# A change to a kernel

A Trainium2 kernel in raw Bass. Each change is traced through the code before it is run; then its result is given, and at the end why.

## The inputs

From the reference program:

~~~python
D_MODEL = 1024
BATCH = 1
SEQ = 256
DEPTH = 1
RNN_WIDTH = 1024
RNN_BLOCKS = 16
RNN_BLOCK_DIM = RNN_WIDTH // RNN_BLOCKS
CONV_WIDTH = 4
LRU_C = 8.0
N_HEADS = 8
HEAD_DIM = 128
ATTN_WIDTH = N_HEADS * HEAD_DIM
ROPE_DIM = HEAD_DIM // 4
ROPE_THETA = 500000.0
MOBA_BLOCK = 256
MOBA_TOPK = 3
Q_CHUNK = 256
N_EXPERTS = 32
TOP_K = 4
D_EXPERT = 1024
SWIGLU_LIMIT = 7.0
SWIGLU_ALPHA = 1.702
EXPERT_ROWS = 256
EPS = 1e-6
NEG = -1e30
kernel_name = 'hybrid_rglru_moba_moe'
_drawn_inputs = setup_inputs
def setup_inputs(seed: int = 0) -> dict:
    key = jax.random.key(seed)
    ks = jax.random.split(key, 21)
    f32 = jnp.float32
    def nrm(k, shape, scale):
        return jax.random.normal(k, shape, f32) * scale
    in_cols = 2 * RNN_WIDTH + 3 * ATTN_WIDTH + 2 * D_MODEL
    u = jax.random.uniform(ks[9], (DEPTH, RNN_WIDTH), f32, minval=0.9, maxval=0.999)
    s_lam = u ** (1.0 / LRU_C)
    return {
        'x': nrm(ks[0], (BATCH, SEQ, D_MODEL), 1.0),
        'norm_mix_g': 1.0 + nrm(ks[1], (DEPTH, D_MODEL), 0.02),
        'w_in': nrm(ks[2], (DEPTH, D_MODEL, in_cols), D_MODEL ** -0.5),
        'conv_w': nrm(ks[3], (DEPTH, CONV_WIDTH, RNN_WIDTH), CONV_WIDTH ** -0.5),
        'conv_b': nrm(ks[4], (DEPTH, RNN_WIDTH), 0.01),
        'lru_wx': nrm(ks[5], (DEPTH, RNN_BLOCKS, RNN_BLOCK_DIM, RNN_BLOCK_DIM), RNN_BLOCK_DIM ** -0.5),
        'lru_bx': nrm(ks[6], (DEPTH, RNN_WIDTH), 0.01),
        'lru_wa': nrm(ks[7], (DEPTH, RNN_BLOCKS, RNN_BLOCK_DIM, RNN_BLOCK_DIM), RNN_BLOCK_DIM ** -0.5),
        'lru_ba': nrm(ks[8], (DEPTH, RNN_WIDTH), 0.01),
        'lru_a_param': jnp.log(s_lam) - jnp.log1p(-s_lam),
        'w_proj_rnn': nrm(ks[10], (DEPTH, RNN_WIDTH, D_MODEL), RNN_WIDTH ** -0.5),
        'w_proj_attn': nrm(ks[11], (DEPTH, ATTN_WIDTH, D_MODEL), ATTN_WIDTH ** -0.5),
        'w_out': nrm(ks[12], (DEPTH, D_MODEL, D_MODEL), D_MODEL ** -0.5),
        'norm_ffn_g': 1.0 + nrm(ks[13], (DEPTH, D_MODEL), 0.02),
        'router_w': nrm(ks[14], (DEPTH, D_MODEL, N_EXPERTS), D_MODEL ** -0.5),
        'router_b': nrm(ks[15], (DEPTH, N_EXPERTS), 0.01),
        'expert_w_gu': nrm(ks[16], (DEPTH, N_EXPERTS, D_MODEL, 2 * D_EXPERT), D_MODEL ** -0.5),
        'expert_b_gu': nrm(ks[17], (DEPTH, N_EXPERTS, 2 * D_EXPERT), 0.01),
        'expert_w_down': nrm(ks[18], (DEPTH, N_EXPERTS, D_EXPERT, D_MODEL), D_EXPERT ** -0.5),
        'expert_b_down': nrm(ks[19], (DEPTH, N_EXPERTS, D_MODEL), 0.01),
        'norm_final_g': 1.0 + nrm(ks[20], (D_MODEL,), 0.02),
    }
def setup_inputs(seed=0):
    import zlib
    import numpy as np
    out = dict(_drawn_inputs(seed))
    spreads = {}
    factors = {'lru_bx': 21.683,
     'lru_ba': 34.255,
     'expert_b_gu': 8.0,
     'expert_b_down': 8.0,
     'norm_final_g': 8.727,
     'router_b': 2.706}
    for name, (base, spread) in spreads.items():
        noise = np.random.default_rng([zlib.crc32(name.encode()), seed]).standard_normal(out[name].shape)
        drawn = base * np.exp(spread * noise) if base else spread * noise
        out[name] = __import__('jax').numpy.asarray(drawn.astype(out[name].dtype))
    for name, factor in factors.items():
        out[name] = (out[name] * factor).astype(out[name].dtype)
    return out
~~~

## The kernel

This version passes the check below. Parts that the changes do not touch are left out, as marked.

~~~python
from contextlib import ExitStack
import numpy as np
import concourse.bass as bass
from concourse import mybir
D = 1024
T = 256
P = 128
KT = D // P
TT = T // P
H = 8
N_E = 32
TOP_K = 4
# ... lines 13 to 15 left out
HALF = D // 2
# ... lines 17 to 24 left out
LAND = 2
# ... lines 26 to 30 left out
PIECES = 4
# ... lines 32 to 40 left out
def program(nc, x, vecs, rope, w_in, lru_wx, lru_wa, w_proj_rnn, w_proj_attn, w_out,
# ... lines 42 to 47 left out
    with ctx:
        def sb(name, shape, dt=f32):
            return ctx.enter_context(nc.sbuf_tensor(name, shape, dt))
        def sem(name):
            return ctx.enter_context(nc.semaphore(name))
# ... lines 53 to 57 left out
        land = [at(f"land{i}", 16 * i, [P, KT, 512]) for i in range(LAND)]
        w_hi = at("w_hi", 32, [P, PIECES, KT, P], f32r)
        w_lo = at("w_lo", 48, [P, PIECES, KT, P], f32r)
        w_hi_rows = at("w_hi_rows", 32, [P, PIECES, 2, 512], f32r)
        w_lo_rows = at("w_lo_rows", 48, [P, PIECES, 2, 512], f32r)
# ... lines 63 to 71 left out
        x_both = at("x_both", 112, [P, 2, KT, T], f32r)
        x_hi, x_lo = x_both[:, 0], x_both[:, 1]
# ... lines 74 to 87 left out
        dn = [at(f"dn{r}", kb, [P, DN_RUN, D]) for r, kb in enumerate((64, 80, 203))]
# ... lines 89 to 92 left out
        g1, l1, act_s = (at(n, 168 + 2 * i, [P, 512]) for i, n in enumerate(("g1", "l1", "act_s")))
# ... lines 94 to 104 left out
        part = [at(f"part{i}", kb, [P, TT, D], bf16) for i, kb in enumerate((160, 164, 192))]
# ... lines 106 to 126 left out
        stat = sb("stat", [P, 72])
        ss, rstd = stat[:, 0:2], stat[:, 2:4]
        ss2, rstd2 = stat[:, 4:6], stat[:, 6:8]
        ss3, rstd3 = stat[:, 8:10], stat[:, 10:12]
        negm, gsum, rsum = stat[:, 12:14], stat[:, 14:16], stat[:, 16:18]
        mx = stat[:, 18:22].rearrange("p (b t) -> p b t", b=2)
        sm = stat[:, 22:26].rearrange("p (b t) -> p b t", b=2)
        gate_sum = stat[:, 22:25]
        cmax = stat[0:1, 26:27]
        spare = stat[:, 27:28]
        eps = stat[:, 28:29]
        cneg, cpos = stat[:, 32:40], stat[:, 40:48]
        spu = stat[:, 48:56]
        sp2 = stat[:, 56:64]
        gcol = stat[:, 68:70]
        ss2p = stat[:, 64:68].rearrange("p (t n) -> p t n", t=TT)
        cnt_i = sb("cnt_i", [1, 1], i32)
        ps = ctx.enter_context(nc.psum_tensor("ps", [P, 8, 512], f32))
        hn_rows = hn[:, :, :].rearrange("q t (k p) -> q t k p", k=KT)
        x_rows = x_sb[:, :, :].rearrange("q t (p k) -> q t k p", k=KT)
        def by_rows(t, run=DN_RUN):
            return t.rearrange("q (j p) -> q j p", j=run)
        def by_columns(t, run=DN_RUN):
# ... lines 150 to 159 stand in the diff
        rest_landed = sem("rest_landed")
        (vec_landed, rope_landed, wx_landed, wa_landed, b4_landed, rw_landed, rbb_landed,
         bdn_landed, gfin_landed, out_landed) = (sem(n + "_landed") for n in (
             "vec", "rope", "wx", "wa", "b4", "rw", "rbb", "bdn", "gfin", "out"))
        rot_landed = [sem("rotq_landed"), sem("rotk_landed")]
        consts_ready, pool_step = sem("consts_ready"), sem("pool_step")
        iota_ready, zrow_ready, identb_ready = sem("iota_ready"), sem("zrow_ready"), sem("identb_ready")
        bias_ready, dve_step = sem("bias_ready"), sem("dve_step")
        ss_ready, var_ready, sd_ready, xs_ready = (sem(n) for n in ("ss_ready", "var_ready", "sd_ready", "xs_ready"))
        xT_filled, xT_ready = sem("xT_filled"), sem("xT_ready")
        xT_hi = sem("xT_hi")
        absap_ready, expap_ready, cc_ready = sem("absap_ready"), sem("expap_ready"), sem("cc_ready")
        xc_ready, rope_done = sem("xc_ready"), sem("rope_done")
        gates_filled, gates_read, tanh_done, a_ready = (sem(n) for n in (
            "gates_filled", "gates_read", "tanh_done", "a_ready"))
        zsig_ready, sxc_ready, a2_ready, m2_ready, mult_ready, gelu_ready, hg_ready, hghi_ready, hglo_ready = (
            sem(n) for n in ("zsig_ready", "sxc_ready", "a2_ready", "m2_ready", "mult_ready", "gelu_ready",
                             "hg_ready", "hghi_ready", "hglo_ready"))
        s_filled, negmax_ready, p_exp, p_ready = (sem(n) for n in (
            "s_filled", "negmax_ready", "p_exp", "p_ready"))
        pT_filled, pT_ready, o_filled, ohi_ready, o_ready = (sem(n) for n in (
            "pT_filled", "pT_ready", "o_filled", "ohi_ready", "o_ready"))
        mixr_done, mixsum_ready, mixT_filled, mixhi_ready, mix_ready = (sem(n) for n in (
# ... lines 183 to 193 left out
        gates_ready, count_ready, gT_filled, gT_ready = (sem(n) for n in (
            "gates_ready", "count_ready", "gT_filled", "gT_ready"))
        sel_ready, gathered, xg_ready = sem("sel_ready"), sem("gathered"), sem("xg_ready")
        gfin_filled, gfin_ready = sem("gfin_filled"), sem("gfin_ready")
        gu_used, dn_used, gu_read = sem("gu_used"), sem("dn_used"), sem("gu_read")
        gu_row_used = sem("gu_row_used")
        wT_filled, wT_ready, glu_ready, sig_ready, t_ready, act_ready = (sem(n) for n in (
            "wT_filled", "wT_ready", "glu_ready", "sig_ready", "t_ready", "act_ready"))
        actT_filled, actT_ready = sem("actT_filled"), sem("actT_ready")
        yhi_ready, ylo_ready = sem("yhi_ready"), sem("ylo_ready")
        added, held = sem("added"), sem("held")
        roots_loaded = sem("roots_loaded")
        last_landed = [sem(f"last_landed{i}") for i in range(len(LAST_ROWS))]
        moe_done, ss3_ready, sd3_ready, fin_ready = (sem(n) for n in (
            "moe_done", "ss3_ready", "sd3_ready", "fin_ready"))
        w_gu_rows = w_gu.rearrange("l e k n -> (l e k) n")
        w_dn_rows = w_down.rearrange("l e k n -> (l e k) n")
        def most_rows(eng):
            eng.wait_ge(count_ready, 1)
            return eng.value_load(cnt_i[0:1, 0:1], min_val=0, max_val=T)
        def overflow_passes(eng, most, body):
            with eng.If(most > SLOTS):
# ... lines 216 to 222 stand in the diff
                return land[u % LAND][:, 2 * p:2 * p + 2, :]
            return land[u % LAND][:, :, p * P:(p + 1) * P]
        def split_to(q, hi):
            p = q % PIECES
            if by_row(q):
                return (w_hi_rows if hi else w_lo_rows)[:, p]
            return (w_hi if hi else w_lo)[:, p]
        block = ctx.enter_context(nc.Block())
        @block.sync
        def _(sp):
            for t in range(TT):
                sp.dma_start(x_sb[:, t, :], x[0, t * P:(t + 1) * P, :]).then_inc(x_landed[t], 16)
            blocks = [w_in[0, :, D * m + c:D * m + c + 512] for m in (0, 2, 3, 1, 4, 5, 6) for c in (0, 512)]
            for w in (w_proj_rnn, w_proj_attn, w_out):
                blocks += [w[0, :, 0:512], w[0, :, 512:1024]]
            def load_early(e, m):
                par = e % 2
                src = w_gu_rows[e * D:(e + 1) * D, :].rearrange("(p k) n -> p k n", p=P)
                sp.dma_start(gu[par][m // 2][:, m % 2 * 2:m % 2 * 2 + 2, :], src[:, 2 * m:2 * m + 2, :]).then_inc(
                    early_landed[par][m], 16)
            def load_gu(row, par, wait):
                src = w_gu_rows[ds(row, D), :].rearrange("(p k) n -> p k n", p=P)
                for m in range(2):
                    wait(2 * m + 1)
                    sp.dma_start(gu[par][m][:, :, :], src[:, GU_RUN * m:GU_RUN * m + GU_RUN, :]).then_inc(
                        gu_landed[par][m], 16)
            def load_half(row, h, room):
                src = w_dn_rows[ds(row + h * HALF, HALF), :].rearrange("(p j) n -> p j n", p=P)
                sp.dma_start(dn[room][:, :, :], src).then_inc(dn_landed[room], 16)
# ... lines 252 to 255 left out
            def load_whole(row, used):
                sp.wait_ge(dn_used, used)
                sp.dma_start(dn_whole[:, :, :], w_dn_rows[ds(row, D), :].rearrange("(p j) n -> p j n", p=P)).then_inc(
                    whole_landed, 16)
            def load_rows_early(e, m, r):
                par = e % 2
                src = w_gu_rows[e * D:(e + 1) * D, :].rearrange("(p k) n -> p k n", p=P)
                sp.dma_start(gu[par][m // 2][:, m % 2 * 2 + r:m % 2 * 2 + r + 1, :],
                             src[:, 2 * m + r:2 * m + r + 1, :]).then_inc(early_landed[par][m], 16)
            def load_ring(j):
                sp.wait_ge(dn_used, j - 2)
                load_half(j // 2 * D, j % 2, j % 3)
            def swap_rope(i, z):
                sp.wait_ge(summed, 8 + 4 * i)
                for half in range(2):
                    sp.dma_start(rot[i][16 * half:16 * half + 16, :, :],
                                 z[16 * (1 - half):16 * (1 - half) + 16, :, :]).then_inc(rot_landed[i], 16)
            for u, src in enumerate(blocks):
                if u == 6:
                    swap_rope(0, z_q)
                if u == 8:
                    swap_rope(1, z_k)
                if u >= LAND:
# ... lines 279 to 288 stand in the diff
                    for q in range(4):
                        sp.dma_start(b4[32 * q:32 * q + 32, :], b_gu[0, :, q * HALF:(q + 1) * HALF]).then_inc(
                            b4_landed, 16)
                    for n, (w, landed) in enumerate(((lru_wx, wx_landed), (lru_wa, wa_landed))):
                        for odd in range(2):
                            src = w[0].rearrange("(j o) i k -> o i j k", o=2)[odd]
                            c = 64 * (n ^ odd)
                            sp.dma_start(w_gates[64 * odd:64 * odd + 64, :, c:c + 64], src).then_inc(landed, 16)
                    sp.dma_start(cos_t[:, :], rope[0]).then_inc(rope_landed, 16)
                    sp.dma_start(sin_t[:, :], rope[1]).then_inc(rope_landed, 16)
                    sp.dma_start(rw[:, :, :], router_w[0].rearrange("(k p) e -> p k e", p=P)).then_inc(rw_landed, 16)
                    sp.dma_start(rbb[:, :], router_b[0:1, :].to_broadcast([P, N_E])).then_inc(rbb_landed, 16)
                if u == 17:
                    sp.wait_ge(hglo_ready, 1)
                    load_rows_early(1, 2, 1)
                    sp.wait_ge(filled, 29)
                    for q in range(4):
                        sp.dma_start(bdn4[32 * q:32 * q + 32, :], b_down[0, :, (q % 2) * HALF:(q % 2 + 1) * HALF]
                                     ).then_inc(bdn_landed, 16)
                if u == 4:
                    load_half(D, 0, 2)
                if u == 13:
                    sp.wait_ge(hg_ready, 1)
# ... lines 312 to 317 left out
                if u == 16:
                    sp.wait_ge(filled, 28)
                    load_early(1, 1)
            sp.wait_ge(filled, 36)
# ... lines 322 to 324 left out
            for m in range(2):
                sp.wait_ge(lo_ready, 76 + 4 * m)
                load_early(0, m)
            for r in range(2):
                sp.wait_ge(filled, 39 + r)
# ... lines 330 to 376 left out
            src = w_dn_rows[E * D + HALF:E * D + D, :].rearrange("(p j) n -> p j n", p=P)
            for r, landed in enumerate((dn_landed[1], rest_landed)):
                sp.dma_start(dn[1][:, 2 * r:2 * r + 2, :], src[:, 2 * r:2 * r + 2, :]).then_inc(landed, 16)
            most = most_rows(sp)
            src = [w_dn_rows[(N_E - 1) * D + h * HALF:(N_E - 1) * D + (h + 1) * HALF, :].rearrange(
                "(p j) n -> p j n", p=P) for h in range(2)]
            for i, (h, a, b) in enumerate(LAST_ROWS):
                sp.wait_ge(gu_used, 4 * (N_E - 2) + 1 + h)
                sp.dma_start(dn_last[h][:, a:b, :], src[h][:, a:b, :]).then_inc(last_landed[i], 16)
# ... lines 386 to 400 left out
        def _(pool):
# ... lines 402 to 424 left out
            pool.wait_ge(filled, 2 * N_BLK)
            pool.memset(zrow[:, :], 0.0).then_inc(zrow_ready, 1)
            pool.tensor_copy(ident_b[:, :], ident[:, :]).then_inc(identb_ready, 1)
            pool.wait_ge(rstd2_ready, 2)
            for q in range(4):
                ks = slice(2 * q, 2 * q + 2)
                pool.tensor_scalar(hn_rows[:, 1, ks], x_rows[:, 1, ks], rstd2[:, 1:2], None, ALU.mult).then_inc(hn_part, 1)
        @block.tensor
        def _(pe):
            mm = nc.tensor.matmul
            def keep_clock(bank, n):
                for _ in range(n):
                    mm(ps[:, bank, :], ones[:, :], ones[:, :].unsqueeze(1).to_broadcast([P, 4, P]),
                       start=True, stop=True)
            pe.wait_ge(consts_ready, 1)
            for _ in range(WARM):
                nc.tensor.transpose(ps[:, 0, 0:P], ident[:, :], ident[:, :])
            for t in range(TT):
                for i in range(4):
                    if i % 2 == 0:
                        pe.wait_ge(xs_ready, 2 * t + i // 2 + 1)
                    for k in (i, i + 4):
                        last = nc.tensor.transpose(ps[:, 4 + i, k // 4 * T + t * P:k // 4 * T + (t + 1) * P],
# ... lines 448 to 459 stand in the diff
                    pe.wait_ge(lo_ready, 2 * h + c + 1)
                    for k in range(KT):
                        last = mm(ps[:, h % 2 * 2 + c, T:2 * T], w_lo[:, (2 * h + c) % PIECES, k, :], x_hi[:, k, :],
# ... lines 463 to 474 stand in the diff
                    q = 2 * h + c
                    p = q % PIECES
                    ks = (2 * p, 2 * p + 1)
                    end = p == PIECES - 1
                    pe.wait_ge(hi_ready, q + 1)
                    if mixing:
                        pe.wait_ge(mixhi_ready, p + 1)
                    def tile(src, k, t):
                        if src is o_hi:
                            return src[:, t, k * P:(k + 1) * P]
                        return src[:, k, t * P:(t + 1) * P]
                    def times_hi(t, src):
                        for k in ks:
                            mm(ps[:, bank + t, :], tile(src, k, t), w_hi_rows[:, p, k % 2, :],
                               start=k == 0 and src is src_hi, stop=False)
                    def times_lo(t):
                        for k in ks:
                            last = mm(ps[:, bank + t, :], tile(src_hi, k, t), w_lo_rows[:, p, k % 2, :],
                                      start=False, stop=k == KT - 1)
                        return last
                    if mixing:
                        for t in range(TT):
                            times_hi(t, src_hi)
                        pe.wait_ge(mix_ready, p + 1)
                        for t in range(TT):
                            times_hi(t, src_lo)
                        pe.wait_ge(lo_ready, q + 1)
                        for t in range(TT):
                            last = times_lo(t)
                    elif end:
                        for t in range(TT):
                            times_hi(t, src_hi)
                            times_hi(t, src_lo)
                            if t == 0:
                                pe.wait_ge(lo_ready, q + 1)
                            last = times_lo(t)
                            if t == 0 and h >= 32:
                                last.then_inc(first_half, 1)
                    else:
                        for t in range(TT):
                            times_hi(t, src_hi)
                            times_hi(t, src_lo)
                        pe.wait_ge(lo_ready, q + 1)
                        for t in range(TT):
                            last = times_lo(t)
                    if c == 0 and between:
                        between()
                last.then_inc(filled, 1)
            def lru_gates(i):
                if i == 0:
                    pe.wait_ge(wx_landed, 32)
                    pe.wait_ge(wa_landed, 32)
                pe.wait_ge(xc_ready, 2 * i + 2)
                if i >= 2:
                    pe.wait_ge(gates_read, 2 * i - 2)
                for j in range(2):
                    for odd in range(2):
                        rows = slice(64 * odd, 64 * odd + 64)
# ... lines 533 to 541 stand in the diff
            def scores(i):
                if i == 0:
                    pe.wait_ge(rope_done, 8)
                    pe.wait_ge(gates_read, KT)
                if i >= 2:
                    pe.wait_ge(negmax_ready, i - 1)
                q, k = z_q[:, i, :], z_k[:, i, :]
                mm(ps[:, 4 + i % 2, 0:P], q[:, 0:P], k[:, 0:P], start=True, stop=True)
                mm(ps[:, 4 + i % 2, P:384], q[:, P:T], k, start=True, stop=True).then_inc(s_filled, 1)
            def transpose_p(i):
                pe.wait_ge(p_ready, i + 1)
                if i >= 1:
                    pe.wait_ge(pT_ready, i)
                for c in range(3):
                    last = nc.tensor.transpose(ps[:, 6, c * P:(c + 1) * P], s_sb[i % 2][:, c * P:(c + 1) * P],
                                               ident[:, :])
                last.then_inc(pT_filled, 1)
            def times_v(i):
                pe.wait_ge(pT_ready, i + 1)
                if i == 0:
                    pe.wait_ge(evicted, 20)
                if i >= 1:
                    pe.wait_ge(o_ready, i)
                v0, v1 = (v_sb[:, t, i * P:(i + 1) * P] for t in range(TT))
                o = ps[:, 7, 0:T]
                mm(o, v0, pT[i % 2][:, 0:T], start=True, stop=False)
                mm(o[:, P:T], v1, pT[i % 2][:, T:384], start=False, stop=True).then_inc(o_filled, 1)
            for h in range(16, 20):
# ... lines 570 to 572 left out
                if h % 2 == 0:
                    pe.wait_ge(summed, h // 2 + 7)
                by_rows_of(h, h // 2 % 2 * 2, x_hi, x_lo)
            for i in range(H):
# ... lines 577 to 579 left out
                by_rows_of(h, h // 2 % 2 * 2, x_hi, x_lo)
# ... lines 581 to 619 left out
            def logits(t, ks):
                for k in ks:
                    last = mm(ps[:, t, 0:N_E], x1T[:, k, t * P:(t + 1) * P], rw[:, k, :],
# ... lines 623 to 627 left out
            def first_logits():
                pe.wait_ge(rw_scaled, 1)
                pe.wait_ge(x1T_ready, 2)
                for k in range(4):
                    last = mm(ps[32 * k:32 * k + 32, 3, 0:T], rw[:, k, :], x1T[:, k, :], start=True, stop=True)
                last.then_inc(lgT_filled, 1)
            def turn_logits(t):
                pe.wait_ge(lgT_ready, 1)
                mm(ps[:, t, 0:N_E], lgT[:, t * P:(t + 1) * P], ident4[:, 0:N_E], start=True, stop=False)
# ... lines 637 to 647 left out
            def open_y(*ks):
                for k in ks:
                    for t in range(TT):
                        mm(ps[:, 2 * t + k // 4, k % 4 * P:(k % 4 + 1) * P], x1T[:, k, t * P:(t + 1) * P],
                           ident[:, :], start=k in (6, 2), stop=False, is_transpose=True)
            def add_bias(par, start=True):
                for c in range(2):
                    for h in range(2):
                        rows = slice(32 * (2 * c + h), 32 * (2 * c + h) + 32)
                        mm(ps[64 * h:64 * h + 64, 4 + c, :], bsel[par][rows, :], b4[rows, :], start=start, stop=False)
# ... lines 658 to 666 left out
            mm(ps[:, 7, 0:N_E], tri[:, :], maskb[:, 0, :], start=True, stop=True)
            mm(ps[:, 7, N_E:2 * N_E], ones[:, :], maskb[:, 0, :], start=True, stop=False)
            mm(ps[:, 7, N_E:2 * N_E], tri[:, :], maskb[:, 1, :], start=False, stop=True)
            mm(ps[:, 7, 64:96], ones[:, :], maskb[:, 0, :], start=True, stop=False)
            mm(ps[:, 7, 64:96], ones[:, :], maskb[:, 1, :], start=False, stop=True).then_inc(pos_filled, 1)
            open_y(4, 5, 2)
            def gather(buf, bank=6):
                for k in range(KT):
                    for n, (t, q) in enumerate((t, q) for t in range(TT) for q in range(3)):
                        last = mm(ps[:, bank, k * SLOTS:(k + 1) * SLOTS], part[q][:, t, k * P:(k + 1) * P],
                                  sel[buf][:, t, 0:SLOTS], start=n == 0, stop=n == 3 * TT - 1)
                last.then_inc(gathered, 1)
            def gather_row(k):
# ... lines 680 to 686 left out
                for t in range(TT):
                    if k == 0:
                        pe.wait_ge(sel0_ready, t + 1)
                    last = mm(to, hn[:, t, k * P:(k + 1) * P], sel0[:, t, :], start=t == 0, stop=t == TT - 1)
# ... lines 691 to 696 left out
            def add_b_down():
                pe.wait_ge(gT_ready, 1)
                pe.wait_ge(bdn_landed, 64)
                for q in range(4):
                    t, rows = q // 2, slice(32 * q, 32 * q + 32)
                    mm(ps[:, q, :], gT4[rows, t * P:(t + 1) * P], bdn4[rows, :], start=False, stop=False)
            def combine(par, t, y):
                for h in range(2):
                    rows = slice(64 * h, 64 * h + 64)
                    mm(ps[:, 2 * t + h, :], wT[par][rows, t * P:(t + 1) * P], y[rows, :], start=False, stop=False)
            def up_row(par, k):
# ... lines 708 to 710 left out
                for c in range(2):
                    for h in range(2):
                        last = mm(ps[64 * h:64 * h + 64, 4 + c, :], xg[:, k * SLOTS:(k + 1) * SLOTS],
# ... lines 714 to 717 left out
                elif m < SPLIT[par]:
                    last.then_inc(gu_row_used, 1)
            def up(E, X, par, early=None, over=False):
# ... lines 721 to 724 left out
                for m in range(4):
                    if early:
                        pe.wait_ge(early_landed[par][m], early_marks(early, m))
                    elif m % 2 == 0:
                        pe.wait_ge(gu_landed[par][m // 2], 8 * E - 16 - 16 * (over or par == 0))
                    for r in range(2):
                        k = 2 * m + r
                        for c in range(2):
                            for h in range(2):
                                last = mm(ps[64 * h:64 * h + 64, 4 + c, :], xg[:, k * SLOTS:(k + 1) * SLOTS],
# ... lines 735 to 742 left out
            def turn_weights(X, par, bank=7):
                pe.wait_ge(sel_ready, X + (par + 1))
                pe.wait_ge(identb_ready, 1)
                for t in range(TT):
                    mm(ps[:, bank, t * P:(t + 1) * P], sel[par][:, t, :], ident_b[:, :], start=True, stop=True)
                for t in range(TT):
                    last = mm(ps[:, bank, T:T + 3], sel[par][:, t, :], gate3[par][:, t, 0:3],
                              start=t == 0, stop=t == TT - 1)
                last.then_inc(wT_filled, 1)
            def turn_act(E, par, whole=False):
                pe.wait_ge(act_ready, E + (par + 1))
                if whole:
                    for j in range(DN_WHOLE):
                        for h in range(2):
                            rows = slice(64 * h, 64 * h + 64)
                            last = mm(ps[rows, 7, j * SLOTS:(j + 1) * SLOTS], act_s[:, j * SLOTS:(j + 1) * SLOTS],
# ... lines 759 to 771 left out
            def down(half, room, bank=6, src=actT, js=range(DN_RUN)):
                for j in js:
                    for h in range(2):
                        last = mm(ps[64 * h:64 * h + 64, bank, :], src[:, j, half * SLOTS:(half + 1) * SLOTS],
# ... lines 776 to 778 left out
            def down_whole(e, bank=6):
                pe.wait_ge(whole_landed, 16 * e - 16 * (RING - 1))
                for j in range(DN_WHOLE):
                    for h in range(2):
                        last = mm(ps[64 * h:64 * h + 64, bank, :], actT[:, j // 2, j % 2 * SLOTS:(j % 2 + 1) * SLOTS],
# ... lines 784 to 860 left out
            def step(E, par, first=False, whole=True, before_whole=True, gained=0, gather_first=False):
# ... lines 862 to 872 left out
                elif not first:
# ... lines 874 to 886 left out
            def last_step():
# ... lines 888 to 899 left out
                for i, (h, a, b) in enumerate(LAST_ROWS):
# ... lines 901 to 912 left out
                for t in range(TT):
                    for h in range(2):
                        rows = slice(64 * h, 64 * h + 64)
                        last = mm(ps[:, 2 * t + h, :], wT[1][rows, t * P:(t + 1) * P].bitcast(f32), y_last[rows, :],
# ... lines 917 to 924 left out
            def spread_gain(h):
                mm(ps[:, 7, :], ident[0:1, 0:1].to_broadcast([1, P]), gfin[0:1, h * HALF:(h + 1) * HALF],
# ... lines 927 to 940 left out
            def again(p):
                pe.wait_ge(held, p)
                for b in range(4):
                    mm(ps[:, b, :], ident[:, :], y_hold[:, b, :], start=True, stop=False)
                pe.wait_ge(sel_ready, PER_PASS * p)
                gather(0)
                with pe.Fori(0, N_E // 2, 1) as i:
                    for par in range(2):
                        expert(p * N_E + 2 * i, p * PER_PASS + 2 * i - 1, par, at_once=True, second=wait_second)
                for b in range(4):
                    last = mm(ps[:, b, :], zrow[0:1, :], ones[0:1, :].unsqueeze(1).to_broadcast([1, 4, P]),
                              start=False, stop=True)
                last.then_inc(added, 1)
            overflow_passes(pe, most, again)
        @block.scalar
        def _(act):
            A = nc.scalar.activation
            act.dma_start(vec[:, :, :], vecs.rearrange("p (n k) -> p n k", n=N_VEC)).then_inc(vec_landed, 16)
            act.wait_ge(spare_ready, 1)
            A(spare, spare, ACT.Sqrt)
            for t in range(TT):
                act.wait_ge(x_landed[t], 16)
                A(xc[:, 4 * t:4 * t + 4, :], x_sb[:, t, :].rearrange("p (c t) -> p c t", c=4), ACT.Square,
                  accum_out=ss[:, t:t + 1]).then_inc(ss_ready, 1)
                act.wait_ge(ss_ready, t + 1)
# ... lines 966 to 976 stand in the diff
                act.wait_ge(filled, h + 1)
                if h < 16:
                    z = (z_x, z_q, z_k, z_gate)[h // 4]
                    b = h % 2 * 2
                    A(z[:, 2 * (h % 4):2 * (h % 4) + 2, :], ps[:, b:b + 2, 0:T], ACT.Copy).then_inc(evicted, 1)
                elif h % 2 == 1:
                    b = h // 2 % 2
                    z = (v_sb, z_gr, z_ga)[h // 4 - 4]
# ... lines 985 to 1008 stand in the diff
                act.wait_ge(gates_filled, j // 2 + 1)
                b, cols = 4 + j // 2 % 2 * 2, slice(j % 2 * T, j % 2 * T + T)
                low, high = slice(0, 64), slice(64, 128)
                A(sx[low, j, :], ps[low, b, cols], ACT.Sigmoid, bias=vec[low, V_BX, j:j + 1])
                A(sx[high, j, :], ps[high, b + 1, cols], ACT.Sigmoid, bias=vec[high, V_BX, j:j + 1])
                A(sa[low, j, :], ps[high, b, cols], ACT.Sigmoid, bias=vec[high, V_BA, j:j + 1])
                A(sa[high, j, :], ps[low, b + 1, cols], ACT.Sigmoid, bias=vec[low, V_BA, j:j + 1]).then_inc(
                    gates_read, 1)
            for h in range(5):
                turn(h)
            A(spare, spare, ACT.Sigmoid)
            for h in range(5, 9):
                turn(h)
                lru_sigmoids(2 * (h - 5))
                lru_sigmoids(2 * (h - 5) + 1)
            act.wait_ge(cc_ready, 1)
            act.wait_ge(gates_read, KT)
            for h in range(9, 11):
                turn(h)
                for j in range(4 * (h - 9), 4 * (h - 9) + 4):
                    A(th[:, j, :], sa[:, j, :], ACT.Tanh, scale=cpos[:, j:j + 1]).then_inc(tanh_done, 1)
            act.wait_ge(tanh_done, KT)
            for h in range(11, 13):
# ... lines 1032 to 1043 left out
            act.wait_ge(summed, 16)
# ... lines 1045 to 1208 left out
        def _(dve):
# ... lines 1210 to 1212 left out
                steps[0] += 1
                ins.then_inc(dve_step, 1)
                dve.wait_ge(dve_step, steps[0])
            def rsqrt_mean(total, r, t, summed, var):
                dve.wait_ge(summed, t + 1)
                V.tensor_scalar(r[:, t:t + 1], total[:, t:t + 1], 1.0 / D, EPS, ALU.mult, ALU.add).then_inc(var, 1)
            def reciprocal_of(r, t, sd):
                dve.wait_ge(sd, t + 1)
                link(V.reciprocal(r[:, t:t + 1], r[:, t:t + 1]))
            V.memset(eps, EPS)
            V.memset(spare, 1.0).then_inc(spare_ready, 1)
            for t in range(TT):
                dve.wait_ge(sd_ready, t + 1)
                V.reciprocal(rstd[:, t:t + 1], rstd[:, t:t + 1]).then_inc(var_ready, 1)
                dve.wait_ge(var_ready, t + 1)
                to, of = (z[:, t, :].rearrange("p (h c) -> p h c", h=2) for z in (xs, x_sb))
                for h in range(2):
                    columns = slice(256 * h, 256 * h + 256)
                    V.tensor_scalar(to[:, :, columns], of[:, :, columns], rstd[:, t:t + 1], None,
                                    ALU.mult).then_inc(xs_ready, 1)
            dve.wait_ge(vec_landed, 16)
            ap = vec[:, V_AP, :]
            V.scalar_tensor_tensor(out=spu, in0=ap, scalar=-1.0, in1=ap, op0=ALU.mult, op1=ALU.max).then_inc(
# ... lines 1236 to 1241 stand in the diff
                dve.wait_ge(xT_hi, k + 1)
# ... lines 1243 to 1250 stand in the diff
                link(V.reciprocal(cpos, cpos))
                link(V.tensor_tensor(spu, spu, cpos, ALU.mult))
                link(V.tensor_tensor(cpos, spu, spu, ALU.mult))
                link(V.tensor_scalar(sp2, cpos, 1.0 / 19, None, ALU.mult))
                for n in (17, 15, 13, 11, 9, 7, 5, 3):
                    link(V.scalar_tensor_tensor(out=sp2, in0=sp2, scalar=1.0 / n, in1=cpos, op0=ALU.add, op1=ALU.mult))
                link(V.scalar_tensor_tensor(out=sp2, in0=sp2, scalar=1.0, in1=spu, op0=ALU.add, op1=ALU.mult))
                link(V.tensor_scalar(spu, ap, -1.0, 0.0, ALU.mult, ALU.max))
                link(V.scalar_tensor_tensor(out=sp2, in0=sp2, scalar=2.0, in1=spu, op0=ALU.mult, op1=ALU.add))
                V.tensor_scalar(cpos, sp2, LRU_C, None, ALU.mult)
                V.tensor_scalar(cneg, sp2, -LRU_C, None, ALU.mult).then_inc(cc_ready, 1)
            def conv(j):
                if j == 0:
                    dve.wait_ge(ss_ready, TT)
                dve.wait_ge(summed, j // 2 + 1)
                z = z_x[:, j, :]
                link(V.tensor_scalar(xc[:, j, :], z, vec[:, V_CONVW + 3, j:j + 1], vec[:, V_CONVB, j:j + 1],
                                     ALU.mult, ALU.add))
                for back in (1, 2, 3):
                    ins = V.scalar_tensor_tensor(out=xc[:, j, back:T], in0=z[:, 0:T - back],
                                                 scalar=vec[:, V_CONVW + 3 - back, j:j + 1], in1=xc[:, j, back:T],
                                                 op0=ALU.mult, op1=ALU.add)
                    if back < 3:
# ... lines 1274 to 1276 left out
            def add_rest(h):
# ... lines 1278 to 1280 left out
                V.tensor_tensor(z, z, ps[:, b:b + 2, T:2 * T], ALU.add).then_inc(summed, 1)
            def split_both(h):
                if 2 < h < 10:
                    add_rest(h - 2)
                split_lo(2 * h)
                split_lo(2 * h + 1)
                if 10 <= h < 18:
                    add_rest(h - 2)
            def gate_input(half):
                dve.wait_ge(gates_read, 4 * half + 4)
                js = slice(4 * half, 4 * half + 4)
                V.tensor_tensor(sx[:, js, :], sx[:, js, :], xc[:, js, :], ALU.mult).then_inc(sxc_ready, 1)
            def rotate(i, z, part):
                if part == 0:
                    dve.wait_ge(rot_landed[i], 32)
                heads = slice(2 * part, 2 * part + 2)
                z, r = z[0:ROPE, heads, :], rot[i][:, heads, :]
                cos, sin = (t[:, :].unsqueeze(1).to_broadcast([ROPE, 2, T]) for t in (cos_t, sin_t))
                V.tensor_tensor(z, z, cos, ALU.mult)
                link(V.tensor_tensor(r, r, sin, ALU.mult))
                V.tensor_tensor(z, z, r, ALU.add).then_inc(rope_done, 1)
            def scan(js):
                for j in js:
# ... lines 1304 to 1311 stand in the diff
                    conv(j)
            V.memset(gates[:, :, :], 0.0)
            V.memset(pos[:, :, :], 0.0).then_inc(bias_ready, 1)
            dve.wait_ge(rw_landed, 16)
            V.tensor_tensor(rw[:, :, :], rw[:, :, :], vec[:, V_GFFN, :].unsqueeze(2).to_broadcast([P, KT, N_E]),
                            ALU.mult).then_inc(rw_scaled, 1)
            for h in range(7, 9):
                split_both(h)
                conv(h - 1)
            split_both(9)
            gate_input(0)
            dve.wait_ge(rope_landed, 32)
            for h in range(10, 14):
                split_both(h)
                rotate(0, z_q, h - 10)
            split_both(14)
            gate_input(1)
            split_both(15)
            dve.wait_ge(a2_ready, 1)
            V.scalar_tensor_tensor(out=th[:, :, :], in0=xc[:, :, :], scalar=1.0, in1=th[:, :, :],
                                   op0=ALU.add, op1=ALU.mult).then_inc(m2_ready, 1)
            for h in range(16, 20):
                split_both(h)
# ... lines 1335 to 1391 left out
            for b in range(2):
                split_both(30 + 2 * b)
                split_both(31 + 2 * b)
                dve.wait_ge(filled, 28 + 2 * b + 2)
# ... lines 1396 to 1398 left out
            def add_attention(b):
                for t in range(TT):
                    if t == 0:
                        dve.wait_ge(first_half, b + 1)
                    else:
                        dve.wait_ge(filled, 32 + 2 * b + 2)
# ... lines 1405 to 1420 left out
            split_lo(2 * 37)
            leave_mix(2)
            leave_mix(3)
            split_lo(2 * 37 + 1)
            split_both(38)
            dve.wait_ge(filled, 38)
# ... lines 1427 to 1437 left out
            for t in range(TT):
                if t == 0:
                    dve.wait_ge(first_half, 3)
                else:
                    dve.wait_ge(filled, 40)
# ... lines 1443 to 1647 left out
~~~

## The check

Each version is built for the chip and then run in the instruction-level simulator with its race detector on. The run must end, and the outputs must be finite and agree with the reference within bounds. A version can fail by a data race, a semaphore race, a deadlock, NaN or inf, wrong values, a read of memory that it has not written, or a refusal by the build. The simulator fills memory that was never written with NaN and refuses most reads of bytes that still belong to an earlier tile.

## Change 1, to the kernel above

~~~diff
--- before.py
+++ after.py
@@ -150,10 +150,11 @@
             return t.rearrange("q (p j) -> q j p", j=run)
         x_landed = [sem(f"x_landed{t}") for t in range(TT)]
         gathered_part, xg_part = sem("gathered_part"), sem("xg_part")
-        first_landed, spare_ready = [sem(f"first_landed{i}") for i in range(2)], sem("spare_ready")
+        first_landed, spare_ready = [sem(f"first_landed{i}") for i in range(3)], sem("spare_ready")
         w_landed = [sem(f"w_landed{i}") for i in range(LAND)]
         hi_ready, lo_ready, filled, evicted = sem("hi_ready"), sem("lo_ready"), sem("filled"), sem("evicted")
         summed = sem("summed")
+        hi_used = sem("hi_used")
         gu_landed = [[sem(f"gu_landed{p}_{m}") for m in range(2)] for p in range(2)]
         early_landed = [[sem(f"early_landed{p}_{m}") for m in range(4)] for p in range(2)]
         dn_landed, whole_landed = [sem(f"dn_landed{r}") for r in range(3)], sem("whole_landed")
@@ -216,7 +217,7 @@
                 with eng.Fori(1, PASSES, 1) as p:
                     body(p)
         def by_row(q):
-            return 2 * 16 <= q
+            return q < PIECES or 2 * 16 <= q
         def piece(q):
             u, p = q // PIECES, q % PIECES
             if by_row(q):
@@ -279,10 +280,8 @@
                     sp.wait_ge(lo_ready, PIECES * (u - LAND + 1))
                 src = src.rearrange("(k p) n -> p k n", p=P)
                 if u == 0:
-                    for i in range(2):
-                        sp.dma_start(land[0][:, :, P * i:P * i + P], src[:, :, P * i:P * i + P]).then_inc(
-                            first_landed[i], 16)
-                    sp.dma_start(land[0][:, :, 256:512], src[:, :, 256:512]).then_inc(w_landed[0], 16)
+                    for i, landed in enumerate((*first_landed, w_landed[0])):
+                        sp.dma_start(land[0][:, 2 * i:2 * i + 2, :], src[:, 2 * i:2 * i + 2, :]).then_inc(landed, 16)
                 else:
                     sp.dma_start(land[u % LAND][:, :, :], src).then_inc(w_landed[u % LAND], 16)
                 if u == 1:
@@ -448,12 +447,27 @@
                                                    xs[:, t, k * P:(k + 1) * P], ident[:, :])
                     if t == TT - 1:
                         last.then_inc(xT_filled, 1)
+            def first_both():
+                for p in range(PIECES):
+                    pe.wait_ge(hi_ready, p + 1)
+                    for k in (2 * p, 2 * p + 1):
+                        pe.wait_ge(xT_ready, k + 1)
+                        for c in range(4):
+                            last = mm(ps[:, c, :], w_hi_rows[:, p, k % 2, c * P:(c + 1) * P], x_both[:, :, k, :],
+                                      start=k == 0, stop=False)
+                    last.then_inc(hi_used, 1)
+                for h in range(2):
+                    for c in (2 * h, 2 * h + 1):
+                        for k in range(KT):
+                            if c == 0 and k % 2 == 0:
+                                pe.wait_ge(lo_ready, k // 2 + 1)
+                            last = mm(ps[:, c, T:2 * T], w_lo_rows[:, k // 2, k % 2, c * P:(c + 1) * P], x_hi[:, k, :],
+                                      start=False, stop=k == KT - 1)
+                    last.then_inc(filled, 1)
             def both_at_once(h):
                 def times_hi(c):
                     pe.wait_ge(hi_ready, 2 * h + c + 1)
                     for k in range(KT):
-                        if h == 0 and c == 0:
-                            pe.wait_ge(xT_ready, k + 1)
                         mm(ps[:, h % 2 * 2 + c, :], w_hi[:, (2 * h + c) % PIECES, k, :], x_both[:, :, k, :],
                            start=k == 0, stop=False)
                 def times_lo(c):
@@ -463,12 +477,8 @@
                                   start=False, stop=k == KT - 1)
                     return last
                 times_hi(0)
-                if h < 2:
-                    times_hi(1)
-                    times_lo(0)
-                else:
-                    times_lo(0)
-                    times_hi(1)
+                times_lo(0)
+                times_hi(1)
                 times_lo(1).then_inc(filled, 1)
             def by_rows_of(h, bank, src_hi, src_lo, mixing=False, between=None):
                 for c in range(2):
@@ -533,9 +543,9 @@
                         last = mm(ps[:, 4 + i % 2 * 2 + odd, j * T:(j + 1) * T], w_gates[rows, 2 * i + j, :],
                                   xc[rows, 2 * i + j, :], start=True, stop=True)
                 last.then_inc(gates_filled, 1)
-            for h in range(16):
-                if h >= 2:
-                    pe.wait_ge(summed, h - 1)
+            first_both()
+            for h in range(2, 16):
+                pe.wait_ge(summed, h - 1)
                 both_at_once(h)
                 if 5 <= h < 9:
                     lru_gates(h - 5)
@@ -966,11 +976,14 @@
                 A(rstd[:, t:t + 1], ss[:, t:t + 1], ACT.Sqrt, scale=1.0 / D, bias=eps).then_inc(sd_ready, 1)
             def split_hi(q):
                 u = q // PIECES
-                if q < 2:
+                if q < 3:
                     act.wait_ge(first_landed[q], 16)
-                if q == 2 or q > 2 and q % PIECES == 0:
+                if q == 3 or q > 3 and q % PIECES == 0:
                     act.wait_ge(w_landed[u % LAND], 16 * (u // LAND + 1))
-                if q >= PIECES:
+                if PIECES <= q < 2 * PIECES:
+                    act.wait_ge(hi_used, q - PIECES + 1)
+                    act.wait_ge(lo_ready, q - PIECES + 1)
+                elif q >= PIECES:
                     act.wait_ge(filled, (q - PIECES) // 2 + 1)
                 A(split_to(q, True), piece(q), ACT.Copy).then_inc(hi_ready, 1)
             def evict(h):
@@ -985,24 +998,23 @@
                     for t in range(TT):
                         A(z[:, t, 512 * b:512 * b + 512], ps[:, 2 * b + t, :], ACT.Copy).then_inc(evicted, 1)
             def turn(h):
-                if h < 8:
+                if 1 <= h < 8:
                     evict(h)
                 if h + 2 < 2 * N_BLK:
                     split_hi(2 * h + 4)
                     split_hi(2 * h + 5)
-                if 8 <= h < 28:
+                if h == 0 or 8 <= h < 28:
                     evict(h)
-            split_hi(0)
             act.wait_ge(vec_landed, 16)
             for k in range(KT):
+                if k % 2 == 0:
+                    split_hi(k // 2)
                 if k < 4:
                     act.wait_ge(xT_filled, k + 1)
                 else:
                     act.wait_ge(xT_ready, k - 3)
                 A(x_hi[:, k, :], ps[:, 4 + k % 4, k // 4 * T:(k // 4 + 1) * T], ACT.Copy,
                   scale=vec[:, V_GMIX, k:k + 1]).then_inc(xT_hi, 1)
-            for q in range(1, PIECES):
-                split_hi(q)
             act.wait_ge(absap_ready, 1)
             A(spu, spu, ACT.Exp, scale=-1.0).then_inc(expap_ready, 1)
             def lru_sigmoids(j):
@@ -1236,6 +1248,8 @@
                 absap_ready, 1)
             def split_lo(q):
                 dve.wait_ge(hi_ready, q + 1)
+                if q == PIECES:
+                    dve.wait_ge(filled, 2)
                 V.tensor_tensor(split_to(q, False), piece(q), split_to(q, True).bitcast(f32), ALU.subtract).then_inc(
                     lo_ready, 1)
             for k in range(KT):
@@ -1243,8 +1257,8 @@
                 V.scalar_tensor_tensor(out=x_lo[:, k, :], in0=ps[:, 4 + k % 4, k // 4 * T:(k // 4 + 1) * T],
                                        scalar=vec[:, V_GMIX, k:k + 1], in1=x_hi[:, k, :].bitcast(f32),
                                        op0=ALU.mult, op1=ALU.subtract).then_inc(xT_ready, 1)
-            for q in range(PIECES):
-                split_lo(q)
+                if k % 2 == 1:
+                    split_lo(k // 2)
             def recurrence_constants():
                 dve.wait_ge(expap_ready, 1)
                 link(V.tensor_scalar(cpos, spu, 2.0, None, ALU.add))
@@ -1304,8 +1318,8 @@
                     ins = V.tensor_tensor_scan(out=xc[:, j, :], data0=sa[:, j, :], data1=sx[:, j, :], initial=0.0,
                                                op0=ALU.mult, op1=ALU.add)
                 link(ins)
+            recurrence_constants()
             add_rest(0)
-            recurrence_constants()
             for h, js in enumerate(((0,), (1,), (2, 3), (4,), (5,)), start=2):
                 split_both(h)
                 for j in js:
~~~

### Trace

1. Hunks in order.
 (a) `first_landed` grows to 3; new semaphore `hi_used`.
 (b) `by_row(q)` becomes true for q 0..3, so `piece` and `split_to` take row slices for block 0.
 (c) Block 0's load becomes four row-pair DMAs into `land[0]`.
 (d) New `first_both`: PSUM banks 0..3, `w_hi_rows`, `w_lo_rows`, `hi_used`, `filled`.
 (e) `both_at_once` loses its h<2 branch and its `xT_ready` wait.
 (f) The PE loop starts at h=2, after `first_both()`.
 (g) `split_hi` gets new waits for q 2..7.
 (h) `turn(0)` evicts after its splits; the ACT prologue interleaves `split_hi` with the x_hi copies.
 (i) `split_lo` waits `filled` 2 at q=4.
 (j) The DVE prologue interleaves `split_lo`.
 (k) `recurrence_constants()` moves before `add_rest(0)`.

2. Layout. `w_hi` is [P,4,8,128] at 32 and `w_hi_rows` is [P,4,2,512] at 32; both give 1024 fp32, 4096 bytes, per slot p. So slot p covers the same bytes under either view, and likewise `w_lo` at 48. For q=2, `piece` returns `land[0][:, 4:6, :]`, shape [P,2,512], and `split_to` returns `w_hi_rows[:, 2]`, the same shape. Shapes agree.

3. DMA coverage. i=0..3 writes `land[0][:, 2i:2i+2, :]` with `first_landed[0..2]`, then `w_landed[0]`. `split_hi(q)` for q=0,1,2 waits `first_landed[q]` 16; q=3 waits `w_landed[0]` at 16*(0+1)=16. Each piece waits exactly for its own DMA, at the full count the Trainium skill asks of a DMA wait. Could `w_landed[0]` be met by another DMA? Block 2 adds to it only after SP passes `lo_ready` 4, and `split_lo(3)` follows `hi_ready` 4, which follows that wait. The order holds. At q=4, `q > 3 and q % PIECES == 0` waits `w_landed[1]` 16; at q=8, `w_landed[0]` 32. The counts fit.

4. Arithmetic of `first_both`. Piece p holds k=2p,2p+1 with all 512 columns. For c=0..3 it multiplies stationary `w_hi_rows[:, p, k % 2, c*P:(c+1)*P]` ([128,128]) by `x_both[:, :, k, :]` (2×256=512 columns) into bank c, `start=k == 0`. Columns 0:T get hi·hi and T:2T get hi·lo. The second phase adds `w_lo`·`x_hi` into T:2T with `stop=k == KT - 1`. Banks 0,1 stand for h=0 and 2,3 for h=1, matching `b = h % 2 * 2` in `evict`. One start per bank: the Trainium skill's page on PSUM says a first matmul clears the whole bank's bits, so would a later start damage a group? Each bank's only start is at k=0 and banks are distinct, so interleaving the four groups is sound. Each result is at most 512 fp32, one bank.

5. Inputs of `first_both`. hi phase: `hi_ready` p+1 and `xT_ready` k+1; x_lo k implies `xT_hi` k+1. lo phase: only c==0 waits `lo_ready` 1..4; c=1..3 follow on the same engine. Operand types are the f32r views that the other matmuls use. Every operand has its writer.

6. Prologue progress, by hand.
 ACT k=0: `split_hi(0)`, then `xT_filled` 1; k=2: `split_hi(1)`; k=4: `split_hi(2)`, then `xT_ready` 1; k=6: `split_hi(3)`, `xT_ready` 3; k=7: `xT_ready` 4.
 DVE k=0: `xT_hi` 1; k=1: `xT_hi` 2, then `split_lo(0)` needing `hi_ready` 1; k=3: `xT_hi` 4, then `split_lo(1)` needing `hi_ready` 2, issued at ACT k=2; k=7: `split_lo(3)` needing `hi_ready` 4, issued at ACT k=6.
 ACT k=4 needs only DVE k=0, and ACT k=7 needs DVE k=3. Neither depends on a later step of the other, so no cycle. Bank 4+k%4 is read by ACT at k+4 only after DVE finished k (`xT_ready`), so the bank-collision rule is respected.

7. Earlier splits: w_hi slots 1..3 and w_lo slots are now written while transposes may still read `xs`. If `xs` shared 32..64 KiB, `split_lo(0)` after `xT_filled` 2 would race with transposes i=2,3. The placement of `xs` is left out; nothing printed shows an overlap, and the verdict cannot rest on it.

8. Reuse of w_hi for q=4..7. Slot q-4 has two readers: PE's hi phase, ending in `hi_used` q-3, and DVE's `split_lo(q-4)`, ending in `lo_ready` q-3. Both are waited. `last.then_inc(hi_used, 1)` is on the 8th matmul of the piece; the Trainium skill states that matmuls complete in program order, so it covers all eight. q=8: `filled` (8-4)//2+1=3 covers h=2, which also waited `lo_ready` 5, thus `split_lo(4)`'s read. q=7: `hi_used` 4 and `lo_ready` 4.

9. Reuse of w_lo. Slot 0 is read in the lo phase by c=0..3, ending at `filled` 2. `split_lo(4)` waits `filled` 2; q=5..7 follow on DVE and inherit that wait. q=8 relies on `hi_ready` 9, itself behind `filled` 3. Covered.

10. Does `filled` 2 lock anything? `filled` 2 needs `hi_ready` 4, `xT_ready` 8 and `lo_ready` 4, all given by the prologues. It needs neither eviction nor `summed`. ACT after the prologue: Exp (needs `absap_ready`, issued early by DVE), then `turn(0)`: `split_hi(4)`, `split_hi(5)`, `evict(0)` on `filled` 1; `turn(1)`: `evict(1)`, `split_hi(6)`, `split_hi(7)`. DVE: constants on `expap_ready`, `add_rest(0)`, then `split_both(2)` with `split_lo(4)`, `split_lo(5)`, then `split_both(3)` with `add_rest(1)` first. PE h=2 waits `summed` 1 and `hi_ready` 5; h=3 waits `summed` 2. All are reachable. SP's block 1 load needs no earlier split; block 2 needs `lo_ready` 4.

11. Eviction banks. `filled` 1 is raised after c=0,1, so ACT reads banks 0,1 while PE writes 2,3. `evict(1)` reads 2,3 after `filled` 2, while DVE reads 0,1. The wait of `add_rest` is in lines 1278 to 1280, left out and unchanged. PE enters banks 0,1 again only at `summed` 1.

12. Removed lines. The `xT_ready` wait of `both_at_once(0)` moved into `first_both`; for h≥2 PE is already past `xT_ready` 8. Swapping the branch drops only h<2 code. `recurrence_constants` uses spu, cpos, sp2 and cneg, none touched by `add_rest`; the `link` counter follows trace order.
 Later middle trip, h=9: `split_hi(22)` and the rest keep old waits, since the new branch covers only `PIECES <= q < 2 * PIECES`.

13. Weighing. No printed line yields a race, cycle or wrong sum. The riskiest new access is ACT's early overwrite of w_hi slots by q=4,5 while PE is still inside `first_both`; `act.wait_ge(hi_used, q - PIECES + 1)` with the `lo_ready` wait closes it, and `dve.wait_ge(filled, 2)` closes its w_lo twin. The residual doubt is unseen placement of `xs`. The forecast is a pass.

Verdict before the run: it passes the check (chance of passing: 88 in 100).

### Result

The version passed the check.

## Why change 1 passed

A near version failed with a data race:

~~~text
RaceCondition: Single-core race (core 0)
WRITE(w_hi_51) without proper synchronization with prior op READ(w_hi_rows_53) which is DVE instruction #15, but this WRITE is only synchronized with DVE instructions through #14.
Prior Instruction I-5122 : DVE TensorTensor wait:S[hi_ready]>=2 out=[dt.float32r@w_lo_rows_54_set+1024:[[4096, 128], [1, 1024]]] in=[dt.float32@land0_49_set+1024:[[4096, 128], [1, 1024]], dt.float32@w_hi_rows_53_set+1024:[[4096, 128], [1, 1024]]] op=AluOpType.subtract  update:S[lo_ready]++1
[cut]
~~~

From that version to this one:

~~~diff
--- before.py
+++ after.py
@@ -983,4 +983,5 @@
                 if PIECES <= q < 2 * PIECES:
                     act.wait_ge(hi_used, q - PIECES + 1)
+                    act.wait_ge(lo_ready, q - PIECES + 1)
                 elif q >= PIECES:
                     act.wait_ge(filled, (q - PIECES) // 2 + 1)
~~~

The tightest place is reuse of the `w_hi` slots by `split_hi(4)` to `split_hi(7)`. Slot p has two readers: PE's hi phase in `first_both`, and DVE's `split_lo(p)`, which subtracts `split_to(q, True)`. The old wait on `filled` covered both, because the lo matmuls before it waited `lo_ready`. The new `hi_used` rises after the hi matmuls alone, which wait only `hi_ready` and `xT_ready`.

The near version lacked `act.wait_ge(lo_ready, q - PIECES + 1)`. Its message names DVE instruction #15, a subtract waiting `hi_ready` 2 at offset 1024, which is slot 1: `split_lo(1)`. The unprotected write to `w_hi` is likely `split_hi(5)`. Its wait, `hi_used` 2, implies `xT_ready` 4, the `x_lo` write of k=3. DVE issues that immediately before `split_lo(1)`, matching "only synchronized with DVE instructions through #14". Slot 0 escaped because ACT had already waited `xT_ready` 4 at k=7, and `split_lo(0)` precedes that point.

With the added line, q=5 waits `lo_ready` 2, raised by `split_lo(1)` itself. The deciding rule, from the message and the code, is that an overwrite needs an ordering after every reader. On the lo side, `dve.wait_ge(filled, 2)` orders `split_lo(4)` after the last `w_lo_rows` matmul of `first_both`; removing that wait was not run.

The trace in hindsight. The forecast was right. Step 8 decided it: it named both readers of a `w_hi` slot, "PE's hi phase" and "DVE's `split_lo(q-4)`", and found both waited. The near run shows the second wait is necessary. Recounted, one sentence is too wide: step 7 has `w_hi` slots 1..3 and the `w_lo` slots written while transposes may still read `xs`. ACT waits `xT_filled` 4 at k=3, which the last transpose raises, so only `split_hi(1)` and `split_lo(0)` can newly overlap the transposes. The verdict did not rest on it.

Two steps leaned on left-out lines: step 7 left the placement of `xs` open, and step 11 took the wait inside `add_rest` as unchanged. The pass settles for the simulator that neither raised a reported race; it shows nothing about the chip.

To carry over. When a wait on a final result is replaced by an earlier semaphore from one reader so that a buffer can be refilled sooner, list every engine that reads the buffer and check that each last read is still waited for.
